# A change to a kernel

A Trainium2 kernel in raw Bass. Each change is traced through the code before it is run; then its result is given, and at the end why.

## The inputs

From the reference program:

~~~python
D_MODEL = 1024
BATCH = 1
SEQ = 256
DEPTH = 1
DEC_BATCH = 1
DEC_SEQ = 1024
PAST_LEN = 128
D_MIX = D_MODEL
POOL_WIDTH = D_MIX // 2
POOL_WINDOWS = (2, 4, 8, 16)
POOL_GROUP = POOL_WIDTH // len(POOL_WINDOWS)
MLSTM_WIDTH = D_MIX - POOL_WIDTH
MLSTM_HEADS = 4
MLSTM_HEAD_DIM = MLSTM_WIDTH // MLSTM_HEADS
CHUNK = 128
N_GATE_COLS = 4 * MLSTM_HEADS
OFF_POOL = 0
OFF_Q = OFF_POOL + POOL_WIDTH
OFF_K = OFF_Q + MLSTM_WIDTH
OFF_V = OFF_K + MLSTM_WIDTH
OFF_O = OFF_V + MLSTM_WIDTH
OFF_G = OFF_O + MLSTM_WIDTH
P_IN = OFF_G + N_GATE_COLS
N_GROUPS = 4
EXPERTS_PER_GROUP = 8
N_EXPERTS = N_GROUPS * EXPERTS_PER_GROUP
TOP_K_INNER = 2
D_EXPERT = D_MODEL // 2
MOE_BLOCK = 128
EPS = 1e-6
kernel_name = "hymba_pool_mlstm_hmoe_encoder"
_drawn_inputs = setup_inputs
def setup_inputs(seed: int = 0) -> dict:
    key = jax.random.key(seed)
    ks = jax.random.split(key, 20)
    f32 = jnp.float32
    nrm = lambda k, shape, s: jax.random.normal(k, shape, f32) * s
    H = MLSTM_HEADS
    i_bias = nrm(ks[6], (DEPTH, 2 * H), 0.1)
    f_bias = jnp.tile(jnp.linspace(3.0, 6.0, H, dtype=f32), 2)[None, :] + nrm(ks[7], (DEPTH, 2 * H), 0.1)
    return {
        "x_prompt": nrm(ks[0], (BATCH, SEQ, D_MODEL), 1.0),
        "x_sample": nrm(ks[1], (DEC_BATCH, DEC_SEQ, D_MODEL), 1.0),
        "norm1_g": 1.0 + nrm(ks[2], (DEPTH, D_MODEL), 0.05),
        "w_in": nrm(ks[3], (DEPTH, D_MODEL, P_IN), D_MODEL ** -0.5),
        "pool_w": nrm(ks[4], (DEPTH, len(POOL_WINDOWS), POOL_GROUP, POOL_GROUP), POOL_GROUP ** -0.5),
        "pool_scale": 1.0 + nrm(ks[5], (DEPTH, POOL_WIDTH), 0.1),
        "gate_b": jnp.concatenate([i_bias, f_bias], axis=-1),
        "head_norm_g": 1.0 + nrm(ks[8], (DEPTH, MLSTM_WIDTH), 0.05),
        "w_out": nrm(ks[9], (DEPTH, D_MIX, D_MODEL), D_MIX ** -0.5),
        "norm2_g": 1.0 + nrm(ks[10], (DEPTH, D_MODEL), 0.05),
        "router_group_w": nrm(ks[11], (DEPTH, D_MODEL, N_GROUPS), D_MODEL ** -0.5),
        "router_group_b": nrm(ks[12], (DEPTH, N_GROUPS), 0.01),
        "router_expert_w": nrm(ks[13], (DEPTH, D_MODEL, N_GROUPS, EXPERTS_PER_GROUP), D_MODEL ** -0.5),
        "router_expert_b": nrm(ks[14], (DEPTH, N_GROUPS, EXPERTS_PER_GROUP), 0.01),
        "expert_w_gate": nrm(ks[15], (DEPTH, N_EXPERTS, D_MODEL, D_EXPERT), D_MODEL ** -0.5),
        "expert_w_up": nrm(ks[16], (DEPTH, N_EXPERTS, D_MODEL, D_EXPERT), D_MODEL ** -0.5),
        "expert_w_down": nrm(ks[17], (DEPTH, N_EXPERTS, D_EXPERT, D_MODEL), D_EXPERT ** -0.5),
        "final_norm_g": 1.0 + nrm(ks[18], (D_MODEL,), 0.05),
    }
def setup_inputs(seed=0):
    import zlib
    import numpy as np
    out = dict(_drawn_inputs(seed))
    spreads = {}
    factors = {'router_group_b': 3.399, 'router_expert_b': 3.554}
    for name, (base, spread) in spreads.items():
        noise = np.random.default_rng([zlib.crc32(name.encode()), seed]).standard_normal(out[name].shape)
        drawn = base * np.exp(spread * noise) if base else spread * noise
        out[name] = __import__('jax').numpy.asarray(drawn.astype(out[name].dtype))
    for name, factor in factors.items():
        out[name] = (out[name] * factor).astype(out[name].dtype)
    return out
~~~

## The kernel

This version passes the check below. Parts that the changes do not touch are left out, as marked.

~~~python
from contextlib import ExitStack
import numpy as np
import concourse.bass as bass
from concourse import mybir
F32 = mybir.dt.float32
F32R = mybir.dt.float32r
BF16 = mybir.dt.bfloat16
I32 = mybir.dt.int32
ALU = mybir.AluOpType
ACT = mybir.ActivationFunctionType
AX = mybir.AxisListType
P = 128
KB = 1024
EPS = 1e-6
MASKED = -1e30
def build(nc, x_prompt, x_sample, norm1_g, w_in, pool_w, pool_scale, gate_b, head_norm_g, w_out,
# ... lines 17 to 20 left out
    T = S0 + S1
    NT = T // P
# ... lines 23 to 28 left out
    GR = router_group_w.shape[2]
    EPG = router_expert_w.shape[3]
    E = GR * EPG
    F = expert_w_gate.shape[3]
    KF = F // P
    NL = GR + E
    CAP = T
    SEGS = [(0, 512), (512, 512), (1024, 256)]
# ... lines 37 to 43 stand in the diff
    ogate_dram = nc.dram_tensor("ogateT", (MW, T), F32).ap()
    rows_dram = nc.dram_tensor("gate_rows", (NT, H // 2, 4, 2, P), F32).ap()
    units_dram = nc.dram_tensor("mlstm_units", (NT, H // 2, P, 5, 2, P), F32).ap()
    def tokens(t, a, b):
        return (a[0, t * P:(t + 1) * P, :] if t < C0 else b[0, (t - C0) * P:(t - C0 + 1) * P, :])
    base = (nc.sbuf_base + 63) // 64 * 64
    top = [base]
    def at(name, off, shape, dt):
        return nc.alloc_sbuf_tensor_at(name, shape, dt, offset=off)
# ... lines 53 to 57 left out
    ident = const("ident", [P, P])
# ... lines 59 to 64 left out
    first_row = const("first_row", [P, 1], I32)
# ... lines 66 to 73 left out
    ramp_i = const("ramp_i", [P, EPG + E], I32)
    ramp = const("ramp", [P, EPG])
    ebase = const("ebase", [P, E])
# ... lines 77 to 87 left out
    ROWS = top[0]
    inter_rows = const("inter_rows", [P, T])
    negm_rows = const("negm_rows", [P, T])
    mixf = at("mixf", ROWS, [P, 2, KD, P], F32)
    rt = at("rt", ROWS + 8 * KB, [P, 512], F32)
    sentinel = at("sentinel", ROWS, [80, E * CAP // 80], I32)
    slot_ramp_i = at("slot_ramp_i", ROWS + 8 * KB, [P, P + 1], I32)
# ... lines 95 to 98 left out
    wts = const("wts", [P, 4, NT])
    chosen = const("chosen", [P, NT, E], BF16)
# ... lines 101 to 103 left out
    xT_hi = at("xT_hi", X0, [P, KD, T], F32R)
    xT_lo = at("xT_lo", X0 + 40 * KB, [P, KD, T], F32R)
    W0 = X0 + 80 * KB
    w_hi = at("w_hi", W0, [P, 4, KD, P], F32R)
    w_lo = at("w_lo", W0 + 16 * KB, [P, 4, KD, P], F32R)
    w_st = at("w_st", W0 + 32 * KB, [P, 2, KD, P], F32)
    Q0 = W0 + 40 * KB
    qT = at("qT", Q0, [P, H, T], F32)
    kT = at("kT", Q0 + 20 * KB, [P, H, T], F32)
    v = at("v", Q0 + 40 * KB, [P, NT, H, P + 1], F32)
# ... lines 114 to 120 left out
    xn = at("xn", A0 + 12 * KB, [P, 2, D], F32)
    g1_b = at("g1_b", A0 + 20 * KB, [P, D], F32)
    junk = at("junk", A0 + 24 * KB, [P, D], F32)
    g_i, g_f, g_e, g_b, g_m = (at(n, A0 + 5 * KB * i, [64, T], F32)
                               for i, n in enumerate(("g_i", "g_f", "g_e", "g_b", "g_m")))
    V0 = Q0 + 40 * KB + 4 * NT * H * (P + 1)
    ev = at("ev", V0, [P, 4, 512], F32)
    END = V0 + 8 * KB
    assert END <= nc.sbuf_usable_end, (END, nc.sbuf_usable_end, R0)
    h_fb = at("h_fb", X0, [P, 2, NT, MW], F32)
    wo_hi = at("wo_hi", X0 + 40 * KB, [P, KD, D], F32R)
    state = at("state", X0 + 72 * KB, [P, 2, H, P + 1], F32)
    dn = at("dn", X0 + 77 * KB, [P, 2, H], F32)
    rdn = at("rdn", X0 + 77 * KB + 64, [P, 2, H], F32)
    wo_lo = at("wo_lo", W0, [P, KD, D], F32R)
    W_ST = W0 + 32 * KB
    ROWS2 = ROWS + 5 * KB
    WGT_F, QI_F, WGT_B, QI_B, KEY_B = range(5)
    stages = [[(at(f"stage{i}", off, [P, 5, 2, P], F32), 0, 5)] for i, off in enumerate((V0, ROWS, ROWS2, W_ST))]
    stages.append([(at("stage4a", V0 + 5 * KB, [P, 3, 2, P], F32), 0, 3), (at("stage4b", W_ST + 5 * KB, [P, 2, 2, P], F32), 3, 5)])
# ... lines 141 to 144 left out
    first_units = at("first_units", X0 + 40 * KB, [P, KD, T], F32)
    units = [at(f"units{i}", Q0 + 6 * KB * i if i < 3 else V0, [P, H // 2, 6, P], F32) for i in range(4)]
# ... lines 147 to 158 left out
    mix_lo = [at("mix_lo0", W_ST + 4 * KB, [P, KD, P], F32R), cbuf("mix_lo1", [P, KD, P], F32R)]
# ... lines 160 to 162 left out
    x1 = at("x1", END - 4 * NT * D, [P, NT, D], F32)
    g2_b = at("g2_b", X0 + 72 * KB, [P, D], F32)
    og = at("og", X0 + 20 * KB, [P, 2, H, P], F32)
    sq_c = at("sq_c", X0 + 36 * KB, [P, D], F32)
# ... lines 167 to 172 left out
    NST, NRG = 12, 6
    gx = mbuf("gx", [P, 2, D])
    yo = mbuf("yo", [P, 2, D])
    sg = mbuf("sg", [P, F])
    hh = mbuf("hh", [P, F])
    e_st = mbuf("e_st", [P, NST, 2, 512])
    e_hi = mbuf("e_hi", [P, NRG, 2, 512], F32R)
    e_lo = mbuf("e_lo", [P, NRG, 2, 512], F32R)
    ex_hi = mbuf("ex_hi", [P, 2, KD, P], F32R)
    ex_lo = mbuf("ex_lo", [P, 2, KD, P], F32R)
    ht_hi = mbuf("ht_hi", [P, 2, KF, P], F32R)
    ht_lo = mbuf("ht_lo", [P, 2, KF, P], F32R)
    rows_to = mbuf("rows_to", [P, NT * E + 1], I32)
# ... lines 186 to 202 stand in the diff
    ctx = ExitStack()
    with ctx:
        ctx.enter_context(nc.allow_non_contiguous_dma(reason="one word to a partition"))
        def sem(name):
            return ctx.enter_context(nc.semaphore(name))
        consts_in, norms_in, table_set, rw_done = sem("consts_in"), sem("norms_in"), sem("table_set"), sem("rw_done")
        x_load = [sem(f"x_load{i}") for i in range(3)]
        w_load = [sem(f"w_load{i}") for i in range(2)]
        ev_out = [sem(f"ev_out{i}") for i in range(4)]
        gbias_in = sem("gbias_in")
        small_done, first_load = sem("small_done"), sem("first_load")
        pool_step, consts_done, bias_zero, edges_done, gate_slot_zero = (
            sem(n) for n in ("pool_step", "consts_done", "bias_zero", "edges_done", "gate_slot_zero"))
        sq_done, root_done, xn_done, xt_ready, xhi_done, xlo_done = (
            sem(n) for n in ("sq_done", "root_done", "xn_done", "xt_ready", "xhi_done", "xlo_done"))
        pads_zero, whi_done, wlo_done, proj_ready, act_took, gates_took, v_took = (
            sem(n) for n in ("pads_zero", "whi_done", "wlo_done", "proj_ready", "act_took", "gates_took", "v_took"))
        pooled, mixer_ready, ev_full = sem("pooled"), sem("mixer_ready"), sem("ev_full")
        g_abs, g_exp, g_ln, rows_ready, turned, dec_ready, cols_done, v_ones, inter_done, rows_out = (
            sem(n) for n in ("g_abs", "g_exp", "g_ln", "rows_ready", "turned", "dec_ready", "cols_done", "v_ones",
                             "inter_done", "rows_out"))
        blk_in = [sem(f"blk_in{i}") for i in range(5)]
# ... lines 225 to 231 stand in the diff
        wohi_done, wolo_done = sem("wohi_done"), sem("wolo_done")
        c_in = [sem(f"c_in{i}") for i in range(2)]
        xc_in = [sem(f"xc_in{i}") for i in range(2)]
        hsum_done, hss_done, hroot_done, hrecip_done, hn_done, hT_ready, mixf_done, mixhi_done, mixlo_done = (
            sem(n) for n in ("hsum_done", "hss_done", "hroot_done", "hrecip_done", "hn_done", "hT_ready", "mixf_done",
                             "mixhi_done", "mixlo_done"))
        out_ready, x1_done, x1root_done, xn2_done, x1T_ready, x1T_done, logits_ready, logits_taken = (
            sem(n) for n in ("out_ready", "x1_done", "x1root_done", "xn2_done", "x1T_ready", "x1T_done", "logits_ready",
                             "logits_taken"))
        xn2_out = [sem(f"xn2_out{i}") for i in range(2)]
        list_out = [sem(f"list_out{i}") for i in range(2)]
        chosen_done, rank_ready, slots_done, totals_ready, totals_read, wexp_done = (
            sem(n) for n in ("chosen_done", "rank_ready", "slots_done", "totals_ready", "totals_read", "wexp_done"))
        e_load = [sem(f"e_load{i}") for i in range(NST)]
        first_rows, later_rows = sem("first_rows"), sem("later_rows")
        gx_load = [sem(f"gx_load{i}") for i in range(2)]
        ehi_done, elo_done, piece_used, no_row, gx_zero, ext_ready, exhi_done, exlo_done = (
            sem(n) for n in ("ehi_done", "elo_done", "piece_used", "no_row", "gx_zero",
                             "ext_ready", "exhi_done", "exlo_done"))
        sg_done, h_ready, ht_ready, hthi_done, htlo_done, y_left, y_right, row_picked, row_placed = (
            sem(n) for n in ("sg_done", "h_ready", "ht_ready", "hthi_done", "htlo_done", "y_left", "y_right",
# ... lines 253 to 260 stand in the diff
        U, G, U_LAST, O, K, Q, VV = 0, NG - 1, NG, NG + 1, NG + 1 + H, NG + 1 + 2 * H, NG + 1 + 3 * H
        NSL = VV + H
        COL = {U: 0, U_LAST: (NG - 1) * P, Q: PW, K: PW + MW, VV: PW + 2 * MW, O: PW + 3 * MW}
        GATES = PW + 4 * MW
        N_EDGE = sum(w - 1 for w in WINDOWS)
        N_CONST = 7
# ... lines 267 to 348 left out
        def slot_loads(i, b):
            return 8 * i + 16 - 8 * b
# ... lines 351 to 357 left out
        def gu_piece(i, c):
            if isinstance(i, int) and i == 0:
                return c, c, c % NRG, 1
            return 12 * i - 4 + c, (8 + c) % NST, (2 + c) % NRG, i + c // 4
        def down_piece(i, c):
            return 12 * i + 4 + c, 4 + c, (4 + c) % NRG, i + 1
        def last_piece(i, c):
            return 12 * i + 8 + c, 8 + c, (2 + c) % NRG, i + 1
        @block.sync
        def _(sp):
# ... lines 368 to 405 left out
            for m in range(G + 1, NSL - 2):
                slice_in(m)
                for kind, after, ready, rows in ((0, K + 1, rows_ready, negm_rows), (1, Q + 2, inter_done, inter_rows)):
                    if m == after:
                        sp.wait_ge(ready, 1)
                        for d in range(2):
                            for pair in range(H // 2):
                                r = 32 * d + 2 * pair
                                sp.dma_start(rows_dram[:, pair, 2 * d + kind, :, :].rearrange("c h n -> h c n"),
                                             rows[r:r + 2, :].rearrange("h (c n) -> h c n", n=P)).then_inc(rows_out, 16)
            def block_in(i):
# ... lines 417 to 427 left out
                rows = rows_dram[ck, pair, :, :, :]
# ... lines 429 to 470 left out
            def x_again(i):
# ... lines 472 to 474 left out
                sp.dma_start(x1[:, t, :], tokens(t, x_prompt, x_sample)).then_inc(xc_in[i % 2], 16)
# ... lines 476 to 519 left out
            def piece_in(piece, src, d2):
                number, slot, _, _ = piece
                wait(sp, elo_done, number - NST + 1)
                dst = e_st[:, slot, :, :]
                sp.dma_start(dst if d2 else dst.rearrange("p a n -> p (a n)"), src).then_inc(e_load[slot], 16)
            def gu_in(i, c):
                w = expert_w_up if c % 2 else expert_w_gate
                kk = 2 * (c // 2)
                piece_in(gu_piece(i, c), w[0, bass.ds(expert_at(i), 1), :, :]
                         .rearrange("a (p k) n -> p (a k) n", k=KD)[:, kk:kk + 2, :], True)
            def down_in(piece, e, c):
                piece_in(piece, expert_w_down[0, bass.ds(expert_at(e), 1), :, :]
# ... lines 532 to 538 left out
            for i in range(2):
                sp.wait_ge(xn2_out[i], 32 * (NT // 2))
# ... lines 541 to 547 left out
            blocks = list_dram.rearrange("(r p e) a -> p r (e a)", p=P, e=E)
            sp.dma_start(rows_to[:, 0:E], blocks[:, 0, :]).then_inc(first_rows, 16)
            for c in range(4):
                gu_in(1, c)
            sp.dma_start(rows_to[:, E:NT * E].rearrange("p (r e) -> p r e", e=E),
# ... lines 553 to 561 left out
            n_half = load_half_steps(sp)
            with sp.Fori(2, n_half) as j:
                step(2 * j)
                step(2 * j + 1)
            last = 2 * n_half - 1
            for c in range(4):
                down_in(last_piece(last, c), last, c)
            sp.dma_start(gf_b[:, :], final_norm_g.rearrange("(a d) -> a d", a=1).broadcast_to([P, D])).then_inc(norms_in, 16)
# ... lines 570 to 583 stand in the diff
                sp.wait_ge(f_done, t + 1)
                sp.dma_start(tokens(t, y_prompt, y_sample), x1[:, t, :]).then_inc(f_out, 16)
            sp.wait_ge(f_out, 16 * NT)
        @block.gpsimd
        def _(pool):
            def x_in_tile(t):
# ... lines 590 to 594 left out
            pool.memset(ident[:, :], 0.0).then_inc(pool_step, 1)
            pool.wait_ge(pool_step, 1)
            pool.affine_select(out=ident[:, :], in_=ident[:, :], compare_op=ALU.not_equal, fill=1.0, base=0,
# ... lines 598 to 606 left out
            for tile, value in ((laterb[:, :], 1.0), (edge[:, :, :], 1.0)):
                pool.memset(tile, value).then_inc(pool_step, 1)
            pool.wait_ge(pool_step, 3)
# ... lines 610 to 616 left out
            pool.iota(rowval[:, :, :], pattern=[[T, 2], [P, NT]], base=0, channel_multiplier=1).then_inc(consts_done, 1)
            pool.iota(sentinel[:, :], pattern=[[0, E * CAP // 80 // P], [1, P]], base=2 * T,
                      channel_multiplier=0).then_inc(pool_step, 1)
            pool.iota(ramp_i[:, 0:EPG], pattern=[[-1, EPG]], base=EPG, channel_multiplier=0).then_inc(pool_step, 1)
            pool.iota(ramp_i[:, EPG:EPG + E].rearrange("p (g e) -> p g e", g=GR), pattern=[[1, GR], [GR, EPG]], base=0,
                      channel_multiplier=0).then_inc(pool_step, 1)
            pool.wait_ge(pool_step, 6)
            pool.tensor_copy(ramp[:, :], ramp_i[:, 0:EPG]).then_inc(consts_done, 1)
            pool.tensor_copy(ebase[:, :], ramp_i[:, EPG:EPG + E]).then_inc(consts_done, 1)
            pool.iota(slot_ramp_i[:, 0:P], pattern=[[E, P]], base=0, channel_multiplier=0).then_inc(pool_step, 1)
            pool.iota(slot_ramp_i[:, P:P + 1], pattern=[[0, 1]], base=0, channel_multiplier=1).then_inc(pool_step, 1)
            pool.wait_ge(pool_step, 8)
            pool.tensor_copy(slot_ramp[:, :], slot_ramp_i[:, 0:P]).then_inc(pool_step, 1)
            pool.memset(token_parts[:, :, 3], 1.0).then_inc(pool_step, 1)
            for i in range(NT):
                pool.tensor_copy(token_parts[:, i, 0:1], slot_ramp_i[:, P:P + 1])
                pool.memset(token_parts[:, i, 1:2], float(order[i])).then_inc(pool_step, 1)
            for part, size in enumerate((float(T), -float(T))):
                pool.memset(turn_sizes[:, part:part + 1], size).then_inc(pool_step, 1)
            for part, size in enumerate((1.0, float(P), 0.0, -2.0 * T)):
                pool.memset(part_sizes[:, part:part + 1], size).then_inc(pool_step, 1)
            pool.wait_ge(pool_step, 26)
            pool.dma_start(list_dram.rearrange("(q n) a -> q (n a)", q=80), sentinel[:, :]).then_inc(table_set, 16)
# ... lines 640 to 644 left out
            pool.wait_ge(table_set, 16)
# ... lines 646 to 652 left out
            def entries_out(i):
                pool.wait_ge(slots_done, 2 * i + 2)
                for k in range(2):
                    pool.indirect_dma_start(
                        out=list_dram, out_offset=bass.IndirectOffsetOnAxis(ap=slot_i[:, i, k:k + 1], axis=0),
                        in_=entry[:, order[i], k:k + 1], in_offset=None).then_inc(list_out[i % 2], 16)
            for i, t in enumerate(order):
# ... lines 660 to 663 left out
                for copy in range(2):
                    pool.dma_start(xn2_dram[copy * T + t * P:copy * T + (t + 1) * P, :],
                                   xn2[:, i % 2, :]).then_inc(xn2_out[i % 2], 16)
                if i >= 1:
                    entries_out(i - 1)
            for i in range(2):
                pool.wait_ge(xn2_out[i], 32 * (NT // 2))
            def rows_in(i, b):
                wait(pool, ext_ready, 2 * i - 2)
# ... lines 673 to 680 stand in the diff
                    rows = row_of[:, b:b + 1]
                pool.indirect_dma_start(
                    out=gx[:, b, :], out_offset=None, in_=xn2_dram,
                    in_offset=bass.IndirectOffsetOnAxis(ap=rows, axis=0),
                    bounds_check=2 * T - 1, oob_is_err=False).then_inc(gx_load[b], 16)
            def rows_out(i, b):
                pool.wait_ge(y_left, i + 1)
                pool.wait_ge(y_right, i + 1)
                pool.tensor_copy(row_to[:, b:b + 1], rows_to[:, bass.ds(i, 1)]).then_inc(row_placed, 1)
                pool.wait_ge(row_placed, i + 1)
                pool.sem_inc(pool_past, 1)
# ... lines 692 to 743 stand in the diff
        def _(pe):
            def product3(out, a, b, start, stop):
                (a_hi, a_lo), (b_hi, b_lo) = a, b
                pe.matmul(out, a_hi, b_hi, start=start, stop=False)
                pe.matmul(out, a_hi, b_lo, start=False, stop=False)
                return pe.matmul(out, a_lo, b_hi, start=False, stop=stop)
            def one_row(row):
                return ident[0:64, row:row + 1].broadcast_to([64, P])
            def x_transposes(t):
# ... lines 753 to 755 left out
                for k in range(KD):
                    last = pe.transpose(psum[:, 4 + 2 * (t % 2) + k // 4, (k % 4) * P:(k % 4 + 1) * P],
                                        xn[:, t % 2, k:D:KD], ident[:, :])
                last.then_inc(xt_ready, 1)
            pe.wait_ge(consts_done, 1)
            def keep_warm(count):
                for _ in range(count):
                    pe.matmul(psum[:, 3, 0:P], ident[:, :], ident[:, :], start=True, stop=True)
# ... lines 764 to 786 left out
            def block_scores(i):
# ... lines 788 to 797 left out
                for hh_ in range(2):
                    pe.transpose(psum[:, 4 + i % 4, hh_ * P:(hh_ + 1) * P], kT[:, 2 * pair + hh_, tok], ident[:, :])
# ... lines 800 to 891 left out
            def x1_transposes(t):
# ... lines 893 to 895 left out
                for k in range(KD):
                    last = pe.transpose(psum[:, 5 + k // 4, (k % 4) * P:(k % 4 + 1) * P], x1[:, order[t], k:D:KD],
                                        ident[:, :])
# ... lines 899 to 909 left out
            def ranks(t):
                pe.wait_ge(chosen_done, t + 1)
                for t2 in range(t):
                    pe.matmul(psum[:, 7, 64:64 + E], onesb[:, :], chosen[:, t2, :], start=(t2 == 0), stop=False)
                pe.matmul(psum[:, 7, 64:64 + E], laterb[:, :], chosen[:, t, :], start=(t == 0),
# ... lines 915 to 918 left out
            def keep_busy(count):
                for n in range(count):
                    pe.matmul(psum[:, 4, :], mix_hi[1][:, n % KD, :], mix_hi[1][:, 0:4, :], start=True, stop=True)
# ... lines 922 to 947 left out
            keep_busy(4)
            x1_transposes(NT - 1)
            ranks(NT - 2)
            keep_busy(3)
            router(NT - 1)
            keep_busy(18)
            ranks(NT - 1)
            pe.wait_ge(slots_done, 2 * NT - 1)
            for t in range(NT):
                last = pe.matmul(psum[:, 7, 200:204], one_hot_rows[:, t, :], token_parts[:, t, :], start=(t == 0),
                                 stop=(t == NT - 1))
            last.then_inc(totals_ready, 1)
# ... lines 960 to 970 stand in the diff
                for half in range(2):
                    for k in range(4 * half, 4 * half + 4):
                        last = pe.transpose(psum[:, 2 + half, (k % 4) * P:(k % 4 + 1) * P], gx[:, b, k:D:KD], ident[:, :])
                    last.then_inc(ext_ready, 1)
            def gate_up(i, b):
                wait(pe, h_ready, i)
                for c in range(8):
                    if c % 4 == 0:
                        pe.wait_ge(exlo_done, 2 * i + 1 + c // 4)
                    number, _, r, _ = gu_piece(i, c)
                    pe.wait_ge(elo_done, number + 1)
# ... lines 982 to 986 left out
            def down(piece, i, b, turned=None):
# ... lines 988 to 990 left out
                for c in range(4):
                    number, _, r, _ = piece(c)
                    pe.wait_ge(elo_done, number + 1)
# ... lines 994 to 999 left out
            def h_turn(i):
                pe.wait_ge(h_ready, i + 1)
                for k in range(KF):
                    last = pe.transpose(psum[:, 6, k * P:(k + 1) * P], hh[:, k:F:KF], ident[:, :])
# ... lines 1004 to 1009 left out
            keep_busy(5)
# ... lines 1011 to 1016 left out
            n_half = load_half_steps(pe)
            with pe.Fori(2, n_half) as j:
                step(2 * j, 0)
                step(2 * j + 1, 1)
            last_i = 2 * n_half - 1
            down(lambda c: last_piece(last_i, c), last_i, 1)
        @block.scalar
        def _(act):
            steps = [0]
            def link(ins):
                steps[0] += 1
                ins.then_inc(act_step, 1)
                act.wait_ge(act_step, steps[0])
# ... lines 1030 to 1214 left out
            def hi_part(piece):
                number, slot, r, loads = piece
                act.wait_ge(e_load[slot], 16 * loads)
                wait(act, piece_used, number - NRG + 1)
                act.activation(e_hi[:, r, :, :], e_st[:, slot, :, :], ACT.Copy).then_inc(ehi_done, 1)
# ... lines 1220 to 1224 left out
            for t in range(NT + 1):
# ... lines 1226 to 1233 left out
                if t == NT:
                    act.wait_ge(xn2_done, NT)
                    for c in range(4):
                        hi_part(gu_piece(0, c))
# ... lines 1238 to 1255 left out
            def y_half(i, b, whole):
                act.wait_ge(piece_used, whole)
                wait(act, y_out[b], outs_before(i, b))
                act.activation(yo[:, b, 0:512], psum[:, 4, :], ACT.Copy).then_inc(y_left, 1)
            def silu(i):
                act.wait_ge(piece_used, gu_piece(i, 7)[0] + 1)
                wait(act, h_ready, i)
                act.activation(sg[:, :], psum[:, 0, :], ACT.Silu).then_inc(sg_done, 1)
            def step(i, b, split=0):
                for c in range(split, 2):
                    hi_part(gu_piece(i, c))
                if not split:
                    hi_part(gu_piece(i, 2))
                if not isinstance(i, int) or i >= 2:
                    y_half(i - 2, b, down_piece(i - 1, 3)[0] + 1)
                for c in range(max(split, 3), 8):
                    hi_part(gu_piece(i, c))
# ... lines 1273 to 1277 left out
            for c in range(4, 6):
                hi_part(gu_piece(0, c))
            ex_hi_part(0, 0)
            for c in range(6, 8):
                hi_part(gu_piece(0, c))
            for c in range(4):
                hi_part(gu_piece(1, c))
# ... lines 1285 to 1290 left out
            n_half = load_half_steps(act)
            with act.Fori(2, n_half) as j:
                step(2 * j, 0)
                step(2 * j + 1, 1)
            last_i = 2 * n_half - 1
            for c in range(4):
                hi_part(last_piece(last_i, c))
                if c == 0:
# ... lines 1299 to 1305 stand in the diff
                act.activation(wts[:, 3, t:t + 1], wts[:, 2, t:t + 1], ACT.Sqrt, bias=epsc[:, :],
                               scale=1.0 / D).then_inc(f_root, 1)
        @block.vector
        def _(dve):
            steps = [0]
            def link(ins):
                steps[0] += 1
                ins.then_inc(dve_step, 1)
                dve.wait_ge(dve_step, steps[0])
            def w_part(m):
                dve.wait_ge(whi_done, m + 1)
                dve.tensor_tensor(w_lo[:, m % 4, :, :], w_st[:, m % 2, :, :], w_hi[:, m % 4, :, :].bitcast(F32),
                                  ALU.subtract).then_inc(wlo_done, 1)
            def x_part(t):
                dve.wait_ge(xhi_done, t + 1)
                b = 4 + 2 * (t % 2)
                for half in range(2):
                    k = slice(4 * half, 4 * half + 4)
                    ins = dve.tensor_tensor(xT_lo[:, k, t * P:(t + 1) * P],
                                            psum[:, b + half, :].rearrange("p (k n) -> p k n", k=4),
                                            xT_hi[:, k, t * P:(t + 1) * P].bitcast(F32), ALU.subtract)
# ... lines 1327 to 1333 left out
            def x_norm(t):
# ... lines 1335 to 1338 left out
                dve.scalar_tensor_tensor(out=xn[:, t % 2, :], in0=x_in[:, t % 3, :], scalar=stat[:, 1, t:t + 1],
                                         in1=g1_b[:, :], op0=ALU.mult, op1=ALU.mult).then_inc(xn_done, 1)
# ... lines 1341 to 1358 left out
            def pool_group(g):
# ... lines 1360 to 1363 left out
                link(dve.tensor_tensor(ps_a[:, 1:PADW], src[:, 0:PADW - 1], src[:, 1:PADW], ALU.add))
                lo, hi, cur = 1, PADW, 0
                while 2 * r < w:
                    lo, hi = lo + r, hi - r
                    link(dve.tensor_tensor(bufs[1 - cur][:, lo:hi], bufs[cur][:, lo - r:hi - r],
                                           bufs[cur][:, lo + r:hi + r], ALU.add))
                    cur, r = 1 - cur, 2 * r
                sums = bufs[cur]
                for seq, length in enumerate((S0, S1)):
                    for c, e in ((pos[seq], 0), (pos[seq] + length - 8, 8)):
                        ins = dve.tensor_tensor(sums[:, c:c + 8], sums[:, c:c + 8], edge[:, g, e:e + 8], ALU.mult)
# ... lines 1375 to 1398 left out
            def gates_in(s, n):
# ... lines 1400 to 1404 left out
                dve.tensor_scalar(g_f[:, a:a + length], psum[64:P, n % 4, 0:length], gbias[:, 1:2], None,
                                  ALU.add).then_inc(gates_took, 1)
# ... lines 1407 to 1417 left out
            def gate_rows_stabilised():
# ... lines 1419 to 1431 left out
                dve.wait_ge(table_set, 16)
# ... lines 1433 to 1441 left out
                dve.tensor_tensor(mlast[:, :], mprev[:, :], mlast[:, :], ALU.subtract).then_inc(rows_ready, 1)
# ... lines 1443 to 1460 left out
            for n, (kind, m, s) in enumerate(proj):
# ... lines 1462 to 1472 left out
                if kind == "g" and s == NS - 1:
                    dve.wait_ge(gates_took, 3)
                    dve.scalar_tensor_tensor(out=g_e[:, :], in0=g_f[:, :], scalar=-1.0, in1=g_f[:, :],
                                             op0=ALU.mult, op1=ALU.min).then_inc(g_abs, 1)
# ... lines 1477 to 1483 left out
            dve.tensor_tensor(rw[:, :, :], rw[:, :, :], g2_cols[:, :].unsqueeze(2).broadcast_to([P, KD, NL]),
                              ALU.mult).then_inc(rw_done, 1)
# ... lines 1486 to 1513 left out
            def head_sum(i):
                t = order[i]
                dve.wait_ge(h_done, complete_after(t))
                dve.tensor_tensor(h_fb[:, 0, t, :], h_fb[:, 0, t, :], h_fb[:, 1, t, :], ALU.add).then_inc(hsum_done, 1)
# ... lines 1518 to 1529 left out
            def mix_lo_part(i):
                b = i % 2
                dve.wait_ge(mixhi_done, i + 1)
                dve.tensor_tensor(mix_lo[b][:, :, :], mixf[:, b, :, :], mix_hi[b][:, :, :].bitcast(F32),
                                  ALU.subtract).then_inc(mixlo_done, 1)
            summed = 0
            for n in range(NU):
# ... lines 1537 to 1542 left out
                if i is not None:
                    dve.wait_ge(wohi_done, i + 1)
                    dve.tensor_tensor(wo_lo[:, i, :], w_st[:, i % 2, :, :].rearrange("p k n -> p (k n)"),
                                      wo_hi[:, i, :].bitcast(F32), ALU.subtract).then_inc(wolo_done, 1)
# ... lines 1547 to 1553 left out
            def residual(i):
# ... lines 1555 to 1558 left out
                dve.tensor_tensor(x1_t, x1_t, two(2 * b), ALU.add).then_inc(x1_done, 1)
            def second_norm(i):
# ... lines 1561 to 1563 left out
                if i >= 2:
                    dve.wait_ge(xn2_out[b], 32 * (i // 2))
                if i == 0:
                    dve.wait_ge(norms_in, 32)
                dve.scalar_tensor_tensor(out=xn2[:, b, :], in0=x1[:, t, :], scalar=stat[:, 3, i:i + 1],
                                         in1=g2_b[:, :], op0=ALU.mult, op1=ALU.mult).then_inc(xn2_done, 1)
# ... lines 1570 to 1581 left out
            def route(t):
                dve.wait_ge(logits_ready, t + 1)
                wait(dve, chosen_done, t)
                dve.scalar_tensor_tensor(out=rt[:, 16:16 + NL], in0=psum[:, 7, 0:NL], scalar=stat[:, 3, t:t + 1],
                                         in1=rbias[:, :], op0=ALU.mult, op1=ALU.add).then_inc(logits_taken, 1)
# ... lines 1587 to 1594 left out
                link(dve.scalar_tensor_tensor(out=esel2, in0=oh_e[:, 0:EPG], scalar=MASKED, in1=esel,
                                              op0=ALU.mult, op1=ALU.add))
# ... lines 1597 to 1599 left out
                dve.scalar_tensor_tensor(out=entry[:, order[t], :], in0=turn_sizes[:, :], scalar=swap,
                                         in1=rowval[:, :, order[t]], op0=ALU.mult, op1=ALU.add)
                dve.tensor_tensor(rd21[:, order[t]:order[t] + 1], etop2, etop, ALU.subtract)
                for k in range(2):
                    ins = dve.tensor_tensor(both[:, k * E:(k + 1) * E].rearrange("p (g e) -> p g e", g=GR),
                                            oh_g.unsqueeze(2).broadcast_to([P, GR, EPG]),
                                            oh_e[:, k * EPG:(k + 1) * EPG].unsqueeze(1).broadcast_to([P, GR, EPG]),
                                            ALU.mult)
                link(ins)
                dve.tensor_tensor(chosen[:, t, :], both[:, 0:E], both[:, E:2 * E], ALU.add).then_inc(chosen_done, 1)
            def list_rows(t):
                dve.wait_ge(rank_ready, t + 1)
                wait(dve, slots_done, 2 * t)
                link(dve.scalar_tensor_tensor(out=rank, in0=psum[:, 7, 64:64 + E], scalar=float(E), in1=ebase[:, :],
                                              op0=ALU.mult, op1=ALU.add))
                dve.tensor_copy(token_parts[:, t, 2:3], both[:, E:E + 1])
                dve.scalar_tensor_tensor(out=one_hot_rows[:, t, :], in0=slot_ramp[:, :], scalar=rank[:, 0:1],
                                         in1=chosen[:, t, 0:1].broadcast_to([P, P]), op0=ALU.is_equal,
                                         op1=ALU.mult).then_inc(slots_done, 1)
                link(dve.tensor_tensor(prod.rearrange("p (k e) -> p k e", k=2), both.rearrange("p (k e) -> p k e", k=2),
                                       rank.unsqueeze(1).broadcast_to([P, 2, E]), ALU.mult))
                link(dve.tensor_reduce(slot_f, prod.rearrange("p (k e) -> p k e", k=2), AX.X, ALU.add))
                dve.tensor_copy(slot_i[:, t, :], slot_f).then_inc(slots_done, 1)
            def lo_part(piece):
                number, slot, r, _ = piece
                dve.wait_ge(ehi_done, number + 1)
                dve.tensor_tensor(e_lo[:, r, :, :], e_st[:, slot, :, :], e_hi[:, r, :, :].bitcast(F32),
                                  ALU.subtract).then_inc(elo_done, 1)
# ... lines 1628 to 1647 left out
            link(dve.tensor_tensor(rt[:, 324:328], psum[:, 7, 200:204], part_sizes[:, :], ALU.mult))
            link(dve.tensor_reduce(rt[:, 328:329], rt[:, 324:328], AX.X, ALU.add))
            dve.tensor_scalar(first_row[:, :], rt[:, 328:329], 2.0 * T, None, ALU.add).then_inc(totals_read, 1)
            dve.wait_ge(totals_ready, 2)
            link(dve.tensor_reduce(rt[0:1, 330:331], psum[0:1, 5, 0:E], AX.X, ALU.max))
            link(dve.tensor_scalar(half_steps[0:1, 1:2], rt[0:1, 330:331], -1.0, None, ALU.add))
# ... lines 1654 to 1656 left out
            def ex_lo_part(i, b):
                for half in range(2):
                    k = slice(4 * half, 4 * half + 4)
                    dve.wait_ge(exhi_done, 2 * i + 1 + half)
                    dve.tensor_tensor(ex_lo[:, b, k, :], psum[:, 2 + half, :].rearrange("p (k n) -> p k n", k=4),
                                      ex_hi[:, b, k, :].bitcast(F32), ALU.subtract).then_inc(exlo_done, 1)
            def ht_lo_part(i, b):
                dve.wait_ge(hthi_done, i + 1)
                dve.tensor_tensor(ht_lo[:, b, :, :], psum[:, 6, :].rearrange("p (k n) -> p k n", k=KF),
                                  ht_hi[:, b, :, :].bitcast(F32), ALU.subtract).then_inc(htlo_done, 1)
            def y_half(i, b, whole):
# ... lines 1668 to 1679 stand in the diff
                if not split:
                    lo_part(gu_piece(i, 2))
                if not isinstance(i, int) or i >= 2:
                    y_half(i - 2, b, down_piece(i - 1, 3)[0] + 1)
                for c in range(max(split, 3), 8):
# ... lines 1685 to 1693 stand in the diff
            link(dve.tensor_tensor(wts[:, 2, :], wts[:, 0, :], wts[:, 1, :], ALU.mult))
            link(dve.reciprocal(wts[:, 0, :], wts[:, 2, :]))
            link(dve.tensor_tensor(wts[:, 1, :], wts[:, 0, :], rd21[:, :], ALU.mult))
# ... lines 1697 to 1719 stand in the diff
            step(2, 0)
            step(3, 1)
            n_half = load_half_steps(dve)
            with dve.Fori(2, n_half) as j:
                step(2 * j, 0)
                step(2 * j + 1, 1)
            last_i = 2 * n_half - 1
            for c in range(4):
# ... lines 1728 to 1744 stand in the diff
                if t == 0:
# ... lines 1746 to 1752 stand in the diff
                    late_sum(t)
                if t >= 1:
                    final_norm(t - 1)
_INS = ["x_prompt", "x_sample", "norm1_g", "w_in", "pool_w", "pool_scale", "gate_b", "head_norm_g", "w_out",
        "norm2_g", "router_group_w", "router_group_b", "router_expert_w", "router_expert_b",
        "expert_w_gate", "expert_w_up", "expert_w_down", "final_norm_g"]
def kernel(**inputs):
# ... lines 1760 to 1765 left out
    for name in _INS:
        a = _np.ascontiguousarray(inputs[name])
        arrays[f"in_{name}_dram"] = a
        args.append(nc.dram_tensor(f"in_{name}_dram", a.shape, _mybir.dt.from_np(a.dtype), kind="ExternalInput").ap())
    for i, name in enumerate(("x_prompt", "x_sample")):
        args.append(nc.dram_tensor(f"out_{i}_dram", inputs[name].shape, _mybir.dt.float32, kind="ExternalOutput").ap())
# ... lines 1772 to 1774 left out
~~~

## The check

Each version is built for the chip and then run in the instruction-level simulator with its race detector on. The run must end, and the outputs must be finite and agree with the reference within bounds. A version can fail by a data race, a semaphore race, a deadlock, NaN or inf, wrong values, a read of memory that it has not written, or a refusal by the build. The simulator fills memory that was never written with NaN and refuses most reads of bytes that still belong to an earlier tile.

## Change 1, to the kernel above

~~~diff
--- before.py
+++ after.py
@@ -37,7 +37,6 @@
     SPANS = SEGS + [(0, 256), (256, 256)]
     assert (NT, KD, NG, H, KF, E) == (10, 8, 4, 4, 4, 32) and D == 1024
     xn2_dram = nc.dram_tensor("xn2_scratch", (2 * T, D), F32).ap()
-    w_dram = nc.dram_tensor("entry_weights", (2 * T, 1), F32).ap()
     y_dram = nc.dram_tensor("expert_rows", (2 * T, D), F32).ap()
     list_dram = nc.dram_tensor("row_lists", (CAP * E, 1), I32).ap()
     pooled_dram = nc.dram_tensor("pooledT", (PW, T), F32).ap()
@@ -186,17 +185,14 @@
     row_of = mbuf("row_of", [P, 2], I32)
     row_to = mbuf("row_to", [P, 2], I32)
     assert m_off[0] <= END - 4 * NT * D
-    w_rows = at("w_rows", ROWS, [2 * NT, P], F32)
-    w_row = at("w_row", ROWS + KB, [P, 2], F32)
     gf_b = at("gf_b", ROWS + 4 * KB, [P, D], F32)
-    N_ADDED = 5
     def spare(slot):
         return e_st[:, slot, :, :].rearrange("p a n -> p (a n)")
     def early_slot(t):
-        return t - N_ADDED
+        return t
     def late_slot(t):
-        return (5 + t) % NST
-    SQUARES = 3
+        return (NT + t) % NST
+    SQUARES = 8
     psum = nc.alloc_psum_tensor("psum", [P, 8, 512], F32)
     def two(i):
         return psum[:, i:i + 2, :]
@@ -225,7 +221,6 @@
         blk_out = [sem(f"blk_out{i}") for i in range(5)]
         masked, kq_ready, wgt_done, s_done = (sem(n) for n in ("masked", "kq_ready", "wgt_done", "s_done"))
         unit_in = [sem(f"unit_in{i}") for i in range(4)]
-        rows_added = [sem(f"rows_added{i}") for i in range(NT // 2)]
         num_ready, kv_ready, rdn_done, state_done, h_done = (
             sem(n) for n in ("num_ready", "kv_ready", "rdn_done", "state_done", "h_done"))
         wo_load = [sem(f"wo_load{i}") for i in range(2)]
@@ -253,8 +248,6 @@
                              "row_picked", "row_placed"))
         y_out = [sem(f"y_out{i}") for i in range(2)]
         f_out, f_sum, f_root, f_done = sem("f_out"), sem("f_sum"), sem("f_root"), sem("f_done")
-        weights_step = sem("weights_step")
-        factor_in = [sem(f"factor_in{i}") for i in range(2)]
         pool_past = sem("pool_past")
         dve_step, act_step = sem("dve_step"), sem("act_step")
         block = ctx.enter_context(nc.Block())
@@ -570,14 +563,16 @@
             sp.wait_ge(elo_done, down_piece(last, 3)[0] + 1)
             for b in range(2):
                 sp.wait_ge(y_out[b], 16 * n_half - 32)
-            for t in range(N_ADDED, NT):
+            for t in range(NT):
                 slot = early_slot(t)
+                if slot >= 8:
+                    sp.wait_ge(elo_done, last_piece(last, slot - 8)[0] + 1)
                 sp.dma_start(spare(slot), y_dram[t * P:(t + 1) * P, :]).then_inc(e_load[slot], 16)
             for b in range(2):
                 sp.wait_ge(y_out[b], 16 * n_half)
             for t in range(NT):
                 slot = late_slot(t)
-                if slot < NT - N_ADDED:
+                if slot < NT:
                     sp.wait_ge(f_sum, slot + 1)
                 sp.dma_start(spare(slot), y_dram[T + t * P:T + (t + 1) * P, :]).then_inc(e_load[slot], 16)
             for t in range(NT):
@@ -673,8 +668,6 @@
                 if isinstance(i, int):
                     rows = rows_to[:, i:i + 1] if i else first_row[:, :]
                 else:
-                    pool.wait_ge(factor_in[b], slot_loads(i - 2, b))
-                    pool.sem_inc(pool_past, 1)
                     pool.tensor_copy(row_of[:, b:b + 1], rows_to[:, bass.ds(i, 1)]).then_inc(row_picked, 1)
                     pool.wait_ge(row_picked, i - 4)
                     pool.sem_inc(pool_past, 1)
@@ -692,52 +685,26 @@
                 pool.indirect_dma_start(
                     out=y_dram, out_offset=bass.IndirectOffsetOnAxis(ap=row_to[:, b:b + 1], axis=0),
                     in_=yo[:, b, :], in_offset=None, bounds_check=2 * T - 1, oob_is_err=False).then_inc(y_out[b], 16)
-            def weights_in(i, b):
-                if isinstance(i, int):
-                    rows = rows_to[:, i:i + 1] if i else first_row[:, :]
-                else:
-                    rows = row_of[:, b:b + 1]
-                pool.indirect_dma_start(
-                    out=w_row[:, b:b + 1], out_offset=None, in_=w_dram,
-                    in_offset=bass.IndirectOffsetOnAxis(ap=rows, axis=0),
-                    bounds_check=2 * T - 1, oob_is_err=False).then_inc(factor_in[b], 16)
-            def add_rows(t):
-                pool.dma_start(x1[:, t, :], y_dram[t * P:(t + 1) * P, :], accum_op=ALU.add).then_inc(rows_added[t], 16)
             pool.wait_ge(gx_zero, 1)
             pool.wait_ge(totals_read, 1)
             rows_in(0, 0)
             pool.sem_inc(pool_step, 1)
             entries_out(NT - 1)
-            pool.wait_ge(weights_step, 3)
-            pool.dma_start(w_dram.rearrange("(q p) a -> q (p a)", p=P), w_rows[:, :]).then_inc(table_set, 16)
-            pool.wait_ge(table_set, 32)
-            weights_in(0, 0)
             pool.wait_ge(first_rows, 16)
             rows_in(1, 1)
-            weights_in(1, 1)
             pool.wait_ge(no_row, 1)
             pool.wait_ge(later_rows, 16)
             rows_in(2, 0)
             rows_in(3, 1)
             rows_out(0, 0)
-            weights_in(2, 0)
-            weights_in(3, 1)
             rows_in(4, 0)
             rows_out(1, 1)
-            weights_in(4, 0)
             n_half = load_half_steps(pool)
             with pool.Fori(2, n_half) as j:
                 rows_in(2 * j + 1, 1)
                 rows_out(2 * j - 2, 0)
-                weights_in(2 * j + 1, 1)
                 rows_in(2 * j + 2, 0)
                 rows_out(2 * j - 1, 1)
-                weights_in(2 * j + 2, 0)
-            for b in range(2):
-                pool.wait_ge(y_out[b], 16 * n_half - 32)
-                pool.sem_inc(pool_past, 1)
-            for t in range(N_ADDED):
-                add_rows(t)
             rows_out(2 * n_half - 2, 0)
             rows_out(2 * n_half - 1, 1)
         @block.tensor
@@ -960,11 +927,7 @@
             for t in range(NT):
                 last = pe.matmul(psum[:, 5, 0:E], onesb[:, :], chosen[:, t, :], start=(t == 0), stop=(t == NT - 1))
             last.then_inc(totals_ready, 1)
-            keep_busy(8)
-            pe.wait_ge(weights_step, 1)
-            pe.transpose(psum[0:2 * NT, 7, 0:P], wts[:, 0:2, :].rearrange("p k t -> p (k t)"),
-                         ident[:, :]).then_inc(weights_step, 1)
-            keep_busy(12)
+            keep_busy(20)
             def ex_transposes(i, b):
                 pe.wait_ge(gx_load[b], slot_loads(i, b))
                 wait(pe, exlo_done, 2 * i)
@@ -1299,7 +1262,7 @@
                     y_half(last_i - 1, 0, down_piece(last_i, 3)[0] + 1)
             y_half(last_i, 1, last_piece(last_i, 3)[0] + 1)
             for t in range(NT):
-                act.wait_ge(f_sum, NT - N_ADDED + t + 1)
+                act.wait_ge(f_sum, NT + t + 1)
                 if t >= 1:
                     act.wait_ge(f_root, t)
                 link(act.activation(spare(SQUARES), x1[:, t, :], ACT.Square, accum_out=wts[:, 2, t:t + 1]))
@@ -1668,12 +1631,10 @@
                 dve.wait_ge(piece_used, whole)
                 wait(dve, y_out[b], outs_before(i, b))
                 dve.tensor_copy(yo[:, b, 512:1024], psum[:, 5, :]).then_inc(y_right, 1)
-            def hidden(i, b):
+            def hidden(i):
                 dve.wait_ge(sg_done, i + 1)
-                dve.wait_ge(factor_in[b], slot_loads(i, b))
                 wait(dve, ht_ready, i)
-                dve.scalar_tensor_tensor(out=hh[:, :], in0=psum[:, 1, :], scalar=w_row[:, b:b + 1], in1=sg[:, :],
-                                         op0=ALU.mult, op1=ALU.mult).then_inc(h_ready, 1)
+                dve.tensor_tensor(hh[:, :], psum[:, 1, :], sg[:, :], ALU.mult).then_inc(h_ready, 1)
             def step(i, b, split=0):
                 for c in range(split, 2):
                     lo_part(gu_piece(i, c))
@@ -1685,9 +1646,20 @@
                     lo_part(gu_piece(i, c))
                 for c in range(4):
                     lo_part(down_piece(i, c))
-                hidden(i, b)
+                hidden(i)
                 ex_lo_part(i + 1, 1 - b)
                 ht_lo_part(i, b)
+            dve.wait_ge(pool_step, 27)
+            for c in range(4):
+                lo_part(gu_piece(0, c))
+            dve.memset(rows_to[:, NT * E:NT * E + 1], 2 * T).then_inc(no_row, 1)
+            ex_lo_part(0, 0)
+            for c in range(4, 8):
+                if c == 5:
+                    dve.wait_ge(xn2_out[0], 32 * (NT // 2))
+                lo_part(gu_piece(0, c))
+            for c in range(4):
+                lo_part(gu_piece(1, c))
             dve.wait_ge(wexp_done, 1)
             dve.tensor_scalar(wts[:, 1, :], rd21[:, :], 1.0, None, ALU.add)
             link(dve.tensor_reduce(wts[:, 0, :], rgs[:, :, :], AX.X, ALU.add))
@@ -1697,23 +1669,8 @@
             link(dve.tensor_tensor(wts[:, 2, :], wts[:, 1, :], wts[:, 0, :], ALU.subtract))
             link(dve.tensor_tensor(wts[:, 2, :], wts[:, 2, :], swapped[:, :], ALU.mult))
             link(dve.tensor_tensor(wts[:, 0, :], wts[:, 0, :], wts[:, 2, :], ALU.add))
-            dve.tensor_tensor(wts[:, 1, :], wts[:, 1, :], wts[:, 2, :], ALU.subtract).then_inc(weights_step, 1)
-            link(dve.memset(w_row[:, :], 0.0))
-            dve.wait_ge(pool_step, 27)
-            for c in range(4):
-                lo_part(gu_piece(0, c))
-                if c == 1:
-                    dve.wait_ge(weights_step, 2)
-                    dve.tensor_copy(w_rows[:, :], psum[0:2 * NT, 7, 0:P]).then_inc(weights_step, 1)
-            dve.memset(rows_to[:, NT * E:NT * E + 1], 2 * T).then_inc(no_row, 1)
-            ex_lo_part(0, 0)
-            for c in range(4, 8):
-                if c == 5:
-                    dve.wait_ge(xn2_out[0], 32 * (NT // 2))
-                lo_part(gu_piece(0, c))
-            for c in range(4):
-                lo_part(gu_piece(1, c))
-            hidden(0, 0)
+            link(dve.tensor_tensor(wts[:, 1, :], wts[:, 1, :], wts[:, 2, :], ALU.subtract))
+            hidden(0)
             ex_lo_part(1, 1)
             ht_lo_part(0, 0)
             step(1, 1, split=4)
@@ -1728,17 +1685,16 @@
                 lo_part(last_piece(last_i, c))
                 if c == 0:
                     y_half(last_i - 1, 0, down_piece(last_i, 3)[0] + 1)
-            y_half(last_i, 1, last_piece(last_i, 3)[0] + 1)
             def early_sum(t):
                 slot = early_slot(t)
                 dve.wait_ge(e_load[slot], 16 * (last_i + 2))
-                dve.tensor_tensor(x1[:, t, :], x1[:, t, :], spare(slot), ALU.add).then_inc(f_sum, 1)
+                dve.scalar_tensor_tensor(out=x1[:, t, :], in0=spare(slot), scalar=wts[:, 0, t:t + 1], in1=x1[:, t, :],
+                                         op0=ALU.mult, op1=ALU.add).then_inc(f_sum, 1)
             def late_sum(t):
                 slot = late_slot(t)
-                if t < N_ADDED:
-                    dve.wait_ge(rows_added[t], 16)
-                dve.wait_ge(e_load[slot], 16 * (last_i + (3 if slot < NT - N_ADDED else 2)))
-                dve.tensor_tensor(x1[:, t, :], x1[:, t, :], spare(slot), ALU.add).then_inc(f_sum, 1)
+                dve.wait_ge(e_load[slot], 16 * (last_i + (3 if slot < NT else 2)))
+                dve.scalar_tensor_tensor(out=x1[:, t, :], in0=spare(slot), scalar=wts[:, 1, t:t + 1], in1=x1[:, t, :],
+                                         op0=ALU.mult, op1=ALU.add).then_inc(f_sum, 1)
             def final_norm(t):
                 dve.wait_ge(f_root, t + 1)
                 link(dve.reciprocal(wts[:, 3, t:t + 1], wts[:, 3, t:t + 1]))
@@ -1746,7 +1702,9 @@
                     dve.wait_ge(norms_in, 48)
                 dve.scalar_tensor_tensor(out=x1[:, t, :], in0=x1[:, t, :], scalar=wts[:, 3, t:t + 1],
                                          in1=gf_b[:, :], op0=ALU.mult, op1=ALU.mult).then_inc(f_done, 1)
-            for t in range(N_ADDED, NT):
+            early_sum(0)
+            y_half(last_i, 1, last_piece(last_i, 3)[0] + 1)
+            for t in range(1, NT):
                 early_sum(t)
             for t in range(NT + 1):
                 if t < NT:
~~~

### Trace

1. Inventory of the diff, in order.
 - `w_dram`, `w_rows` and `w_row` go. `N_ADDED` goes. `early_slot(t)` becomes `t`, `late_slot(t)` becomes `(NT + t) % NST`, and `SQUARES` moves from 3 to 8.
 - Semaphores `rows_added`, `weights_step` and `factor_in` go.
 - Sync: ten early loads of `y_dram[t*P...]` instead of five, with an extra `elo_done` wait for slots 8 and 9. The late loads test `slot < NT`.
 - Pool: in `rows_in`, the `factor_in` wait and one `pool_past` increment go. `weights_in`, `add_rows`, the `w_dram` write and the `table_set` 32 wait go.
 - TensorE: the transpose of `wts` into bank 7 goes, and `keep_busy(8)`/`(12)` become `keep_busy(20)`.
 - ScalarE: the final squares wait for `f_sum` at `NT + t + 1`.
 - VectorE: `hidden(i)` is a plain product. The weight arithmetic moves behind the first `lo_part` calls. The two sums scale by `wts[:, 0, t]` and `wts[:, 1, t]`. `early_sum(0)` precedes the last `y_half`.

2. Slots by hand, NT = 10, NST = 12. Early t = 0..9 takes slots 0..9. Late t = 0, 1 takes slots 10, 11; t = 2..9 takes slots 0..7. Slots 8 and 9 get no late load, so `SQUARES = 8` meets only early block 8. ScalarE writes it after `f_sum >= 11`, which includes `early_sum(8)` (the ninth increment). No clash.

3. Do the load counts match? `gu_piece(last, 4..7)` uses slots 0..3 with loads `last + 1`. `down_piece(last, c)` uses 4..7 with `last + 1`, and `last_piece` uses 8..11 with `last + 1`. An early load therefore brings each slot to 16*(last+2), the value in `early_sum`. A second load in slots 0..7 gives 16*(last+3), chosen by `slot < NT`. Slots 10 and 11 have only one extra load and wait for `last_i + 2`. All agree.

4. Does an early load overwrite a weight piece still being read? Slots 0..7 hold numbers up to 12*last+7, and Sync waits `elo_done >= down_piece(last, 3)[0] + 1`. The low part follows `ehi_done`, so both readers are finished. Slot 8 waits for `last_piece(last, 0)[0] + 1`, slot 9 for piece 1. Slots 10 and 11 have no direct wait, but `y_out[b] >= 16 * n_half` precedes them. The last scatter needs `y_left` and `y_right`, which need `piece_used` through `last_piece(last_i, 3)`, and TensorE used those only after `elo_done`. That chain covers them.

5. Overwriting an early row: late t = 2 into slot 0 waits `f_sum >= 1`, and late t = 9 into slot 7 waits `f_sum >= 8`. Early sums run 0, 1, ..., 9, so the count identifies the right sum. It also proves the preceding load in that slot had landed, so two DMAs never share `e_load[slot]` in flight.

6. Can `early_sum(0)` ahead of `y_half(last_i, 1, ...)` close a cycle? It needs the slot 0 load, which needs `elo_done` through `down_piece(last, 3)` and `y_out[b] >= 16*n_half - 32`. The latter needs n_half - 2 scatters per buffer, the latest for item last-4. Their halves were evacuated in earlier steps. Slot 0 is first in the Sync loop, before the slot 8 wait, and VectorE passed all `last_piece` low parts earlier anyway. `y_out` at 16*n_half is awaited only after the early loads. No cycle.

7. Are the y_dram rows below T complete at 16*n_half - 32? The old code read blocks 0..4 from Pool and 5..9 from Sync under the same bound; the new code reads all ten from Sync under it. The lower copy goes to the earlier of the two experts through `swap`, and `ebase` numbering places experts of one group at least four steps apart, matching the four outstanding scatters. Scatter k+1 on a buffer follows scatter k, because `y_half` waits `y_out[b]` for `outs_before`, so the partial count names fixed scatters. The lines computing `swap` are left out, but are unchanged.

8. Removing the Pool waits: in the loop `row_of[:, b]` is rewritten at item i. Its remaining reader is the gather for i-2. `wait(pool, ext_ready, 2 * i - 2)` means TensorE transposed items through i-2, each after `gx_load[b]`, so that gather is done. The weight gather was the only reader needing `factor_in`. `row_picked >= i - 4` still counts one per item from i = 5. No printed line waits on `pool_past`.

9. `hidden`: `psum[:, 1, :]` times `sg` is one PSUM and one SBUF input into SBUF, which is legal under the Trainium skill's PSUM page (only one tensor input may come from PSUM). `sg_done` follows ScalarE's wait on `gu_piece(i, 7)`, so bank 1 is finished. TensorE's next write waits `h_ready`. Bank 1 stays ordered.

10. Moved weight arithmetic. `wts` is a `const`. `wexp_done` is only awaited later than before, so ScalarE gains no dependence. The final subtraction into `wts[:, 1, :]` is now under `link`, closing the read-after-write. The layout of `rgs`, `rd21` and `swapped` is left out; nothing printed places them under `e_lo`, `ex_lo` or `rows_to`, the buffers now written first. `wait_ge(pool_step, 27)` depends on `totals_read`, incremented earlier, and on `gx_zero`, as before.

11. Are the weights right and still alive at the end? The old `w_dram` received `(k t)` rows of `wts[:, 0:2, :]`, so entry k*T + t*P + p was `wts[p, k, t]`. The new sums use index 0 for rows t*P and index 1 for T + t*P. Down projection is linear in `hh`, so scaling afterwards is equivalent. ScalarE writes only `wts` rows 2 and 3, and `final_norm` only row 3. The factors survive.

12. Sum operands: `spare(slot)` and `x1` are SBUF tensors from partition 0, with a [P, 1] FP32 scalar. In-place x1 is elementwise aligned. ScalarE's square of block t waits for 10 + t + 1, exactly `late_sum(t)`. `x1` no longer has a DMA writer, so `rows_added` is not missed.

13. TensorE: 8 + 12 busy matmuls equal 20, still into bank 4 between the same neighbours. The removed transpose took its `weights_step` waits with it on all three engines. `table_set` at 32 had only the removed Pool wait among printed lines; VectorE's wait is 16.

14. Weighing. No fault was met. The riskiest new access is the early load into slots 8 and 9, closed by `sp.wait_ge(elo_done, last_piece(last, slot - 8)[0] + 1)`. Next is the early read of `y_dram` for all ten blocks, closed by the retained `y_out` bound. What remains is the unseen placement of the weight inputs. The forecast is a pass.

Verdict before the run: it passes the check (chance of passing: 90 in 100).

### Result

The version failed with a data race.

~~~text
RaceCondition: Single-core race (core 0)
READ(x1_137) without proper synchronization with prior op WRITE(x1_137) which is DVE instruction #1349, but this READ is only synchronized with DVE instructions through #1348.
Prior Instruction I-8387 : DVE TensorScalarPtr wait:S[e_load1]>=R[DVE_tmp_8375] out=[dt.float32@x1_137_set+1024:[[10240, 128], [1, 1024]]] in=[dt.float32@e_st_145_set+1024:[[12288, 128], [1, 1024]], dt.float32@wts_89_set+1:[[40, 128], [1, 1]], dt.float32@x1_137_set+1024:[[10240, 128], [1, 1024]]] op0=AluOpType.mult reverse0=False op1=AluOpType.add reverse1=False apply_transpose=False is_tensor_scalar_addr=False is_scalar_tensor_tensor=True is_tensor_tensor_scan=False negate_second_output=False  update:S[f_sum]++1
Current Instruction I-8407 : DVE TensorScalarPtr wait:S[e_load11]>=R[DVE_tmp_8375] out=[dt.float32@x1_137_set+1024:[[10240, 128], [1, 1024]]] in=[dt.float32@e_st_145_set+11264:[[12288, 128], [1, 1024]], dt.float32@wts_89_set+11:[[40, 128], [1, 1]], dt.float32@x1_137_set+1024:[[10240, 128], [1, 1024]]] op0=AluOpType.mult reverse0=False op1=AluOpType.add reverse1=False apply_transpose=False is_tensor_scalar_addr=False is_scalar_tensor_tensor=True is_tensor_tensor_scan=False negate_second_output=False  update:S[f_sum]++1
~~~

## Trying a fix

The message names two VectorE sums on block 1 of `x1` (offset 1024). #1349 is `early_sum(1)`: `e_load1`, `wts` column 1. The reader is `late_sum(1)`: `e_load11`, `wts` column 11. It is ordered only through #1348, the `y_half` copy before `early_sum(1)`, whose `y_right` leads through the last scatter and `y_out` to the late load. Slots 10 and 11 need no `f_sum`. Block 0 is safe because the change put `early_sum(0)` before `y_half`. From t = 2, `final_norm(0)` has waited for `f_root`, behind ScalarE's `f_sum >= 11`. Previously late blocks 0 to 4 had no early sum here; the changed loop `for t in range(1, NT):` exposes block 1. VectorE must wait for the early sums' completion; one wait at `NT` counts all ten and leaves the DMA schedule alone.

~~~diff
--- before.py
+++ after.py
@@ -1707,4 +1707,5 @@
             for t in range(1, NT):
                 early_sum(t)
+            dve.wait_ge(f_sum, NT)
             for t in range(NT + 1):
                 if t < NT:
~~~

Exactly ten early sums increment `f_sum` before the new wait, so it counts every one of them, and every late sum then reads a finished block. The late increments come after the wait, so none races with it. The early sums need no late load, so no cycle arises. The later reads through `final_norm` and the output stores were not reached in the failed run, but their waits agree by hand; a hidden second fault is the small remaining risk. Chance of passing: 92 in 100.

The patched version passed the check.

The pass confirms that one completion wait orders block 1. It was not run on a chip. The patch cures the fault by a real ordering. The count of ten asks for somewhat more than needed: 2 covers block 1, while `late_sum(0)` now also waits for `early_sum(9)` to complete. Nothing of the change is taken back, and no further place to mend shows.

## Why change 1 failed

The rule is the simulator's: queue order on VectorE does not make a read after a write safe. The Trainium skill's VectorE page agrees that the DRAIN does not secure it. Before the change, block 1's first copy was added by DMA and `rows_added[1]` was awaited. The page also measured that one intervening VectorE instruction removes the staleness; nine stand here, so a chip would likely be unharmed.

The trace in hindsight. Step 12 went wrong. It closed the sums with "In-place x1 is elementwise aligned" and left open what makes the early write of a block complete before the late read on the same engine. Step 5 counted `f_sum` only for reuse of the `e_st` slots. Its list starts at late t = 2, and step 2 had already put t = 1 in slot 11, whose load has no such wait.

Following `e_load[11]` back to `y_out`, and noting that the last `y_half` is issued before `for t in range(1, NT)`, would have shown the gap.

Step 12 also said "`rows_added` is not missed". The change made block 1's first sum a VectorE write and removed the wait on `rows_added[1]`, which had ordered the first addition before the late sum; the `e_load[11]` wait does not reach `early_sum(1)`. Blocks 5 to 9 already had early sums, but `final_norm(3)` and its `f_root` wait came before the first of their late sums. "No longer has a DMA writer" is also loose, since Sync still loads `x1` from `tokens(...)`.

To carry over. When a change turns a DMA accumulation into a VectorE one and drops its semaphore, list for each block the wait that proves the earlier VectorE write complete before the later VectorE read, and test the first few blocks separately, since waits in other stages may cover only the rest.
